# A change to a kernel

A Trainium2 kernel in Tile for eight cores. Each change is traced through the code before it is run; then its result is given, and at the end why.

## The inputs

From the reference program:

~~~python
D_MODEL = 2048
BATCH = 1
SEQ = 256
DEPTH = 1
N_MIXERS = 2
N_A_LAYERS = (DEPTH + N_MIXERS - 1) // N_MIXERS
N_B_LAYERS = DEPTH // N_MIXERS
HGRN_EXPAND = 128
HGRN_HEADS = D_MODEL // HGRN_EXPAND
HGRN_KEY_DIM = HGRN_HEADS * HGRN_EXPAND
HGRN_HEAD_V = D_MODEL // HGRN_HEADS
CHUNK = 64
CONV_WIDTH = 3
FFN_DIM = 5632
EPS = 1e-6
kernel_name = "bidir_hgrn2_shortconv_convffn_hybrid"
_drawn_inputs = setup_float32
def setup_float32(seed: int = 0) -> dict:
    key = jax.random.key(0)
    ks = jax.random.split(key, 16)
    D, K, F = D_MODEL, HGRN_KEY_DIM, FFN_DIM
    nrm = lambda k, shape, scale: jax.random.normal(k, shape, jnp.float32) * scale
    return {
        "x": nrm(ks[0], (BATCH, SEQ, D), 1.0),
        "hgrn_w_in": nrm(ks[1], (N_A_LAYERS, D, 3 * K + 2 * D), D ** -0.5),
        "hgrn_w_out": nrm(ks[2], (N_A_LAYERS, D, D), D ** -0.5),
        "hgrn_gnorm": 1.0 + nrm(ks[3], (N_A_LAYERS, HGRN_HEAD_V), 0.02),
        "hgrn_lower_bounds": nrm(ks[4], (2, N_A_LAYERS, K), 1.0),
        "sconv_w_in": nrm(ks[5], (N_B_LAYERS, D, 3 * D), D ** -0.5),
        "sconv_w_conv": nrm(ks[6], (N_B_LAYERS, CONV_WIDTH, D), CONV_WIDTH ** -0.5),
        "sconv_w_out": nrm(ks[7], (N_B_LAYERS, D, D), D ** -0.5),
        "ffn_w_in": nrm(ks[8], (DEPTH, D, 2 * F), D ** -0.5),
        "ffn_w_conv": nrm(ks[9], (DEPTH, CONV_WIDTH, 2 * F), CONV_WIDTH ** -0.5),
        "ffn_w_out": nrm(ks[10], (DEPTH, F, D), F ** -0.5),
        "norm_pre_mix": 1.0 + nrm(ks[11], (DEPTH, D), 0.02),
        "norm_post_mix": 1.0 + nrm(ks[12], (DEPTH, D), 0.02),
        "norm_pre_ffn": 1.0 + nrm(ks[13], (DEPTH, D), 0.02),
        "norm_post_ffn": 1.0 + nrm(ks[14], (DEPTH, D), 0.02),
    }
def setup_float32(seed=0):
    import zlib
    import numpy as np
    out = dict(_drawn_inputs(seed))
    spreads = {}
    factors = {'hgrn_gnorm': 3.392, 'norm_post_mix': 3.532, 'norm_pre_ffn': 3.352, 'norm_post_ffn': 4.829}
    for name, (base, spread) in spreads.items():
        noise = np.random.default_rng([zlib.crc32(name.encode()), seed]).standard_normal(out[name].shape)
        drawn = base * np.exp(spread * noise) if base else spread * noise
        out[name] = __import__('jax').numpy.asarray(drawn.astype(out[name].dtype))
    for name, factor in factors.items():
        out[name] = (out[name] * factor).astype(out[name].dtype)
    return out
def setup_inputs():
    return {k: jnp.asarray(v).astype(jnp.bfloat16) for k, v in setup_float32(0).items()}
~~~

## The kernel

This version passes the check below. Parts that the changes do not touch are left out, as marked.

~~~python
import contextlib
import dataclasses
import ml_dtypes
import numpy as np
import concourse.bass as bass
import concourse.tile as tile
from concourse import mybir
BF = mybir.dt.bfloat16
F32 = mybir.dt.float32
AF = mybir.ActivationFunctionType
ALU = mybir.AluOpType
AX = mybir.AxisListType
GROUPS = [list(range(8))]
D = 2048
SEQ = 256
FFN = 5632
FL = FFN // 8
EPS = 1e-6
BIG = 1e19
HALVES = ((0, 129), (129, 127))
NJ = (65, 127)
JS = (2, 1)
LEVELS = ((0, 0), (1, 1), (2, 2), (3, 3), (5, 4), (6, 5), (7, 6))
NWARM = 7
HOLDS = ((), (17,), (21,), (19,))
def input_shard_spec():
    cores = ("core_a", "core_b", "hbm")
    return {
        "hgrn_w_out": (None, None, cores),
        "ffn_w_out": (None, None, cores),
        "norm_post_mix": (None, cores),
        "norm_post_ffn": (None, cores),
    }
# ... lines 34 to 36 left out
    def fill(slot, h, parity):
        for col in range(128):
            blk = col // h
            lo, hi = blk * h, blk * h + h
            odd = (blk % 2) if parity is None else parity
            out[(t >= lo) & (t <= col) if odd else (t > col) & (t < hi), slot, col] = 1.0
# ... lines 43 to 65 left out
def _parity_table():
    p = np.zeros((8, 128, 2), np.float32)
    for r in range(8):
        p[r, :, 0] = r % 2
        p[r, :, 1] = 1 - r % 2
    return p
def kernel(tc: tile.TileContext, ins: dict, outs: list) -> None:
# ... lines 73 to 86 left out
    with (
        tc.tile_pool(name="const", bufs=1) as cst,
        tc.tile_pool(name="keep", bufs=1) as kp,
        tc.psum_pool(name="banks", bufs=1) as pp,
    ):
        turns = {}
        def bank(b, shape, dt, name):
            if not isinstance(b, int):
                turns[b] = turns.get(b, -1) + 1
                b = b[turns[b] % len(b)]
            return pp.tile(shape, dt, name=name, tag=f"bank{b}")
        ET = mybir.EngineType
        TR, DB, ZB, XB = (6, 7), (4, 5, 1), (3, 0, 4, 5, 1, 2), (6, 7, 4, 3, 5)
        ident = cst.tile([128, 128], BF, name="ident")
        rowsA = cst.tile([16, 128], BF, name="rowsA")
        rowsN = cst.tile([16, 128], BF, name="rowsN")
        rowsB = cst.tile([5, 128], BF, name="rowsB")
        rowsC = cst.tile([6, FL], BF, name="rowsC")
        segt = cst.tile([128, 2, 9, 128], BF, name="segt")
        mskt = cst.tile([128, 5 * 32 + 256], BF, name="mskt")
        nwb = cst.tile([128, 256], BF, name="nwb")
        par = cst.tile([128, 2], F32, name="par")
        epst = cst.tile([128, 1], F32, name="epst")
        dmask = cst.tile([128, 128], F32, name="dmask")
        mean1 = cst.tile([128, 1], BF, name="mean1")
        mean2 = cst.tile([128, 1], BF, name="mean2")
        onesb = cst.tile([128, 128], BF, name="onesb")
        onesf = cst.tile([128, 128], F32, name="onesf")
        zero = cst.tile([128, 512], BF, name="zero")
        colsA = cst.tile([128, 16], F32, name="colsA")
        colsN = cst.tile([128, 16], F32, name="colsN")
        colsB = cst.tile([128, 5], F32, name="colsB")
        w12 = cst.tile([128, 2], F32, name="w12")
        cols2 = cst.tile([128, 7, 6], F32, name="cols2")
        colsm = cst.tile([128, 3], F32, name="colsm")
        xT = kp.tile([128, 16, SEQ], BF, name="xT")
        xoT = kp.tile([128, 2, SEQ], BF, name="xoT")
        wO1 = kp.tile([128, 16, 256], BF, name="wO1")
        wFA = kp.tile([128, 16, 2, 384], BF, name="wFA")
        wFB = kp.tile([128, 16, 2, 320], BF, name="wFB")
        wFm = kp.tile([128, 16, 2, 64], BF, name="wFm")
        wG = kp.tile([128, 8, 5, 256], BF, name="wG")
        wG2 = kp.tile([128, 4, 256], BF, name="wG2")
        malls = [kp.tile([128, 2, 8, (T + 1) // 2 * 2], BF, name=f"mall{hf}") for hf, (_, T) in enumerate(HALVES)]
        stalls = [kp.tile([128, 8, 8], F32, name=f"stall{hf}") for hf in range(2)]
        stalla = kp.tile([128, 8, 2], F32, name="stalla")
        msta = kp.tile([128, 2], F32, name="msta")
        msts = [kp.tile([128, 2, 4], F32, name=f"mst{hf}") for hf in range(2)]
        mms = [kp.tile([128, 2, (T + 1) // 2 * 2], BF, name=f"mm{hf}") for hf, (_, T) in enumerate(HALVES)]
        sps = [kp.tile([128, 2, 4, T], BF, name=f"sp{hf}") for hf, (_, T) in enumerate(HALVES)]
        YS = (((0, 130), (128, 128)), ((0, 66), (66, 64), (128, 128)))
        yall = [[kp.tile([128, 8, n], BF, name=f"yall{hd}{i}") for i, (_, n) in enumerate(YS[hd])] for hd in range(2)]
        def rsqrt(dst, src, scale=1.0):
            return nc.scalar.activation(dst, src, AF.Abs_reciprocal_sqrt, scale=scale, bias=epst[0 : src.shape[0], :])
        def table(name):
            tc.keep_in_program_order(nc.scalar.preload_act_table_set(name))
        RSQRT = "abs_reciprocal_sqrt_and_small"
        xv = x2d.rearrange("(g p) d -> p g d", p=128)
        wv = w_in.rearrange("(c p) (s n) -> p c s n", p=128, s=5)
        def stat_mm(pst, hf, ct, ks, first):
            t0, T = HALVES[hf]
            nj = NJ[hf]
            for j in range(JS[hf]):
                lo = 0 if j == 0 else T - nj
                for k in ks:
                    nc.tensor.matmul(pst[0:nj, j, k : k + 1], sps[hf][:, ct, k, lo : lo + nj], (mean2 if k == 1 else mean1)[:], start=first and j == 0 and k == ks[0], stop=ct == 1, skip_group_check=True)
        def ffw(c, j):
            if j < 10:
                w, k = (wFA, j % 5) if j % 5 < 3 else (wFB, j % 5 - 3)
                return w[:, c, j // 5, k * 128 : k * 128 + 128]
            return wFm[:, c].rearrange("p s n -> p (s n)")
        def pair(jj):
            return (jj, jj + 5) if jj < 5 else (10,)
        T0 = HALVES[0][1]
        PARTS = ((0, 66), (66, T0 - 66))
        TA = T0
        pbs, bs = [], [kp.tile([128, TA], F32, name="b0")]
        def input_term(k, cs):
            for c in cs:
                if c == 0:
                    pbs.append(bank(4, [128, 136], F32, f"pb{k}"))
                nc.tensor.matmul(pbs[k][:, 0:TA], ffw(c, pair(k)[1]), xT[:, c, 0:TA], start=c == 0, stop=c == 15, skip_group_check=True)
        with tc.tile_pool(name="stage1", bufs=1) as s1:
            E = [[s1.tile([128, 3, n, 256], BF, name=f"E{i}{p}") for p, n in enumerate((4, 5))] for i in range(2)]
            wA = s1.tile([128, 16, 2, 256], BF, name="wA")
            wB = s1.tile([128, 16, 256], BF, name="wB")
            wC = s1.tile([128, 16, 2, 256], BF, name="wC")
            wCf = wC[:].rearrange("p c s n -> p (c s n)").rearrange("p (a g n) -> p a g n", a=2, g=2)
            xr = [wCf[:, 0, g, :] for g in range(2)]
            def load_x(eng, lo, n):
                eng.dma_start(wCf[:, 0, :, lo * 256 : (lo + n) * 256], xv[:, :, lo * 256 : (lo + n) * 256])
            def load_w(dst, s, i):
                nc.sync.dma_start(dst, wv[:, 4 * i : 4 * i + 4, s, bass.ds(pid * 256, 256)])
# ... lines 180 to 198 left out
            def hold(i, ins):
                tc.add_manual_dep(wfd[i].ins, ins.ins.name, sync_edge, reason="exchange first")
# ... lines 201 to 216 left out
            def pick(ap, h, odd):
                return ap.rearrange("p d (b two h) -> p d b two h", two=2, h=h)[:, :, :, odd, :]
# ... lines 219 to 228 left out
            xw0 = s1.tile([128, 16, SEQ], BF, name="xw0")
            ssqh = cst.tile([128, 2, 2], F32, name="ssqh")
            ssq0 = cst.tile([128, 2], F32, name="ssq0")
            r0 = cst.tile([128, 2], F32, name="r0")
            nr0 = cst.tile([128, 2], F32, name="nr0")
            wAf = wA[:].rearrange("p c s n -> p (c s n)")
            wBf = wB[:].rearrange("p c n -> p (c n)")
            L = wAf[:, 0:1024].rearrange("p (g n) -> p g n", g=2)
# ... lines 237 to 240 left out
            S = [s1.tile([128, 3, 256], BF, name=f"S{i}") for i in range(2)]
            dgr = s1.tile([128, 2, 128], BF, name="dgr")
            r0b = s1.tile([128, 256], F32, name="r0b")
            kd = s1.tile([128, 2, 256], BF, name="kd")
            AT = wBf[:, 1024:2048].rearrange("p (a b c) -> p a b c", a=2, b=2)
            spread = [s1.tile([128, 2, 4, 32], BF, name=f"spread{i}") for i in range(2)]
            comp = s1.tile([128, 2, 2, 32], BF, name="comp")
            sq = [s1.tile([128, 256], BF, name=f"sq{i}") for i in range(2)]
            rs = [scr[:, 2048 + 256 * i : 2304 + 256 * i] for i in range(2)]
            yt = [scr[:, 256 * i : 256 * i + 256] for i in range(2)]
            ysb = [s1.tile([128, SEQ], BF, name=f"ysb{i}") for i in range(2)]
            with tc.tile_pool(name="tmp", bufs=2) as tp:
                pw = bank(0, [128, 512], F32, "pw")
                for i in range(NWARM):
                    nc.tensor.matmul(pw[:], zero[:, 0:128], zero[:], start=True, stop=True)
                pf = [bank(1 + g, [128, 512], F32, f"pf{g}") for g in range(2)]
                def gates(cs):
                    for c in cs:
                        for g in range(2):
                            nc.tensor.matmul(pf[g][:], xw0[:, c, g * 128 : g * 128 + 128], wA[:, c].rearrange("p s n -> p (s n)"), start=c == 0, stop=c == 15)
                region = contextlib.ExitStack()
                region.enter_context(tc.manual_schedule(engines={ET.PE, ET.Activation, ET.DVE}))
                if True:
                    pts = []
                    def turn(k):
                        pt = bank(XB, [128, 2, 256], BF, "pt")
                        pts.append(pt)
                        for cc in range(2):
                            for g in range(2):
                                c = 2 * k + cc
                                nc.tensor.transpose(pt[:, cc, g * 128 : g * 128 + 128], xr[g][:, c * 128 : c * 128 + 128], ident[:])
                    def scaled_x(dst, cols, k):
                        for cc in range(2):
                            c = 2 * k + cc
                            nc.vector.tensor_scalar(dst[:, c, :], pts[k][:, cc, :], cols[:, c : c + 1], None, mult)
                    def columns(dst, rows, n):
                        p = bank(0, [128, 16], BF, "pr")
                        nc.tensor.transpose(p[:, 0:n], rows[:], ident[0:n, 0:n])
                        nc.vector.tensor_copy(dst[:], p[:, 0:n])
# ... lines 280 to 326 left out
                for i in range(16, len(wfd)):
                    tc.add_manual_dep(wfd[i].ins, wfd[i - (4 if i < 23 else 6 if i < 32 else 3)].ins.name, sync_edge, reason="short queue")
                es = {}
                def proj(dst, w, lo, hi):
                    for i in range(lo, hi):
                        c, hd = i // 2, i % 2
                        nc.tensor.matmul(dst[:, hd, :], w(c)[:, hd * 128 : hd * 128 + 128], xw0[:, c, :], start=i == 0, stop=c == 15, skip_group_check=True)
                def work():
                    for i in range(32):
                        nc.tensor.matmul(pg[:, i % 2, :], wC[:, i // 2, 1, (i % 2) * 128 : (i % 2) * 128 + 128], xw0[:, i // 2, :], start=i == 0, stop=i // 2 == 15, skip_group_check=True)
                        yield 2
                    for hd in range(2):
                        for g in range(2):
                            if g == 0 or hd:
                                pv = bank(((2, 2), (1, 2))[hd][g], [128, 2, 128], F32, f"pv{hd}{g}")
                            for c in range(16):
                                nc.tensor.matmul(pv[:, g, :], xw0[:, c, g * 128 : g * 128 + 128], wC[:, c, 0, hd * 128 : hd * 128 + 128], start=c == 0 and (g == 0 or hd == 1), stop=c == 15, skip_group_check=True)
                                if c == 15:
                                    vs_ready.append((hd, g, pv))
                                yield 1
                vs_ready = []
                def scaled_v():
                    for hd, g, pv in vs_ready:
                        nc.scalar.mul(vs[:, g, hd * 128 : hd * 128 + 128], pv[:, g, :], r0[:, g : g + 1])
                    vs_ready.clear()
                left = [128]
                def fill(n, it=[]):
                    n = max(0, min(n, left[0]))
                    left[0] -= n
                    if not it:
                        it.append(work())
                    while n > 0:
                        n -= next(it[0])
                def scaled(i, ps):
                    zz, e = (scr[:, k : k + 512].rearrange("p (h n) -> p h n", h=2) for k in (512 * i, 2048 + 512 * i))
                    nc.vector.tensor_mul(zz, ps[:], r0b[:].unsqueeze(1).to_broadcast([128, 2, 256]))
                    return zz, e
                def silu_q():
                    zz, e = es["q"] = scaled(0, pq)
                    nc.scalar.activation(e, zz, AF.Exp, scale=-1.0)
                    nc.vector.tensor_scalar(e, e, BIG, 1.0, ALU.min, add)
                def Ev(hd, slot):
                    return E[hd][slot > 3][:, :, slot - 4 * (slot > 3), :]
                def decay(hd, i):
                    part, d, g = i // 4, i // 2 % 2, i % 2
                    lo, n = (4 + g, 4) if part else (1, 3)
                    pd = bank(DB, [128, 4, 128], F32, "pd")
                    nc.tensor.matmul(pd[:, 0:n], L[:, g, d * 256 + hd * 128 : d * 256 + hd * 128 + 128], segt[:, d, lo : lo + n, :], start=True, stop=True)
                    nc.scalar.activation(E[hd][part][:, 2 - 2 * d, lo - 4 * part : lo - 4 * part + n, g * 128 : g * 128 + 128], pd[:, 0:n], AF.Exp, scale=-1.0)
                def keys(hd):
                    pk = bank(TR, [128, 2, 256], BF, "pk")
                    for d in range(2):
                        for g in range(2):
                            nc.tensor.transpose(pk[:, 1 - d, g * 128 : g * 128 + 128], kr[:, g, d * 256 + hd * 128 : d * 256 + hd * 128 + 128], ident[:])
                    nc.vector.tensor_copy(S[hd][:, 0:3:2, :], pk[:])
                    nc.gpsimd.tensor_add(kd[:, hd, :], S[hd][:, 0, :], S[hd][:, 2, :])
                def queries(hd):
                    zz, e = es["q"]
                    nc.vector.tensor_mul(S[hd][:, 1, :], zz[:, hd], e[:, hd])
                def nearest(hd):
                    row = [128, 2, 256]
                    qb = S[hd][:, 1:2, :].to_broadcast(row)
                    v = Ev(hd, 0)
                    for odd in range(2):
                        nc.gpsimd.tensor_copy(pick(v[:, 1:2, :], 1, odd), pick(S[hd][:, 2 - 2 * odd : 3 - 2 * odd, :], 1, odd))
                    nc.vector.tensor_mul(v[:, 0:3:2, :], S[hd][:, 0:3:2, :], qb)
                    nc.vector.tensor_sub(v[:, 0:3:2, :], qb, v[:, 0:3:2, :])
                def fold(hd, part):
                    for slot, lvl in LEVELS[1:4] if part == 0 else LEVELS[4:]:
                        h = 1 << lvl
                        eng = nc.gpsimd if slot in (6, 7) else nc.vector
                        for odd in range(2):
                            o = slice(odd, odd + 2) if h < 32 else slice(0, 3, 2)
                            eng.tensor_mul(pick(Ev(hd, slot)[:, o, :], h, odd), pick(Ev(hd, slot)[:, 0:3:2, :], h, odd), pick(S[hd][:, 1 - odd : 3 - odd, :], h, odd))
                    if part:
                        for slot, odd in ((4, 0), (8, 1)):
                            c = odd * 128
                            nc.vector.tensor_mul(Ev(hd, slot)[:, 0:3:2, c : c + 128], Ev(hd, slot)[:, 0:3:2, c : c + 128], S[hd][:, 1 - odd : 3 - odd, c : c + 128])
                def near(hd):
                    pc = bank(3 + hd, [128, 2, 5, 32], F32, "pc")
                    for g in range(2):
                        for j in range(4):
                            o = g * 128 + j * 32
                            for lvl, slot in enumerate((0, 1, 2, 3, 5)):
# ... lines 411 to 414 left out
                                v = dataclasses.replace(v, ap=ap)
                                nc.tensor.matmul(pc[32 * j : 32 * j + 32, g, lvl, :], Ev(hd, slot)[:, 1, o : o + 32], v, start=True, stop=True, skip_group_check=True, tile_position=(0, 32 * j))
                    return pc
                def near_sum(hd, pc):
                    prod = tp.tile([128, 2, 5, 32], BF, name="prod", tag="prod")
                    nc.vector.tensor_mul(prod[:], pc[:], mskt[:, 0:160].rearrange("p (l t) -> p l t", t=32).unsqueeze(1).to_broadcast([128, 2, 5, 32]))
                    with nc.allow_low_precision("masked terms, one per row"):
                        nc.vector.tensor_reduce(comp[:, hd], prod[:].rearrange("p g l t -> p g t l"), AX.X, add)
                    nc.vector.tensor_mul(spread[hd][:], comp[:, hd].unsqueeze(2).to_broadcast([128, 2, 4, 32]), mskt[:, 288:416].rearrange("p (j t) -> p j t", j=4).unsqueeze(1).to_broadcast([128, 2, 4, 32]))
                def far(hd):
                    pa = bank(5 - 2 * hd, [128, 2, 256], F32, "pa")
                    for g in range(2):
                        o = g * 128
                        nc.tensor.matmul(pa[:, g, o : o + 128], kd[:, hd, o : o + 128], S[hd][:, 1, o : o + 128], start=True, stop=True, skip_group_check=True)
                    nc.tensor.matmul(pa[:, 0, 128:256], Ev(hd, 4)[:, 2, 0:128], Ev(hd, 8)[:, 2, 128:256], start=True, stop=True, skip_group_check=True)
                    nc.tensor.matmul(pa[:, 1, 0:128], Ev(hd, 8)[:, 0, 128:256], Ev(hd, 4)[:, 0, 0:128], start=True, stop=True, skip_group_check=True)
                    for slot, h in ((7, 64), (6, 32)):
                        for g in range(2):
                            for lo in range(0, 128, 2 * h):
                                hi = lo + h
                                o = g * 128
                                nc.tensor.matmul(pa[lo:hi, g, o + hi : o + hi + h], Ev(hd, slot)[:, 2, o + lo : o + hi], Ev(hd, slot)[:, 2, o + hi : o + hi + h], start=True, stop=True, skip_group_check=True, tile_position=(0, lo))
                                nc.tensor.matmul(pa[hi : hi + h, g, o + lo : o + hi], Ev(hd, slot)[:, 0, o + hi : o + hi + h], Ev(hd, slot)[:, 0, o + lo : o + hi], start=True, stop=True, skip_group_check=True, tile_position=(0, hi))
                    return pa
                def far_copy(hd, pa):
                    nc.scalar.copy(AT[:, hd].rearrange("p a b -> p (a b)")[:, 128:384], pa[:].rearrange("p a b -> p (a b)")[:, 128:384])
                def far_sum(hd, pa):
                    paf = pa[:].rearrange("p a b -> p (a b)")
                    af = AT[:, hd].rearrange("p a b -> p (a b)")
                    ad = af.rearrange("p (a b) -> p a b", b=128)[:, 0:4:3, :]
                    pd_ = paf.rearrange("p (a b) -> p a b", b=128)[:, 0:4:3, :]
                    nc.vector.tensor_mul(ad, pd_, mskt[:, 160:288].unsqueeze(1).to_broadcast([128, 2, 128]))
                    nc.vector.tensor_add(ad, ad, spread[hd][:].rearrange("p g j t -> p g (j t)"))
                def heads_out(hd, sg, cs=slice(0, 256)):
                    nc.tensor.matmul(po[hd][:, cs], vs[:, sg, hd * 128 : hd * 128 + 128], AT[:, hd, sg, cs], start=sg == 0, stop=sg == 1, skip_group_check=True)
                def head_square(hd, cs=slice(0, 256)):
                    nc.scalar.activation(sq[hd][:, cs], po[hd][:, cs], AF.Square, scale=128**-0.5)
                def head_gate(hd, cs=slice(0, 256)):
                    nc.vector.scalar_tensor_tensor(yt[hd][:, cs], po[hd][:, cs], colsB[:, 4:5], Gt[:, hd, cs], mult, mult)
                def head_mean(hd, pn, cs=slice(0, 256)):
                    nc.tensor.matmul(pn[:, cs], onesb[:], sq[hd][:, cs], start=True, stop=True)
                def send_y(hd, i):
                    lo, n = YS[hd][i]
                    ya = yall[hd][i][:]
                    last = i == len(YS[hd]) - 1
                    y0 = 130 if last else lo
                    yi = nc.vector.tensor_mul(ysb[hd][:, y0 : lo + n], yt[hd][:, y0 : lo + n], rs[hd][:, y0 : lo + n])
                    for k in HOLDS[hd] if last else ():
                        hold(k, yi)
                    with tc.collective(replica_groups=GROUPS, shared_outs=[ya], sems=1, stream=f"y{hd}{i}") as cc:
                        inc = cc.remote_dma_broadcast_einops(ya, ysb[hd][:, lo : lo + n], remote_sem=cc.sems[0], repeat="R p t -> S p R t")
                        cc.wait_inc(cc.sems[0], inc, acquire=[ya])
                YC = (slice(0, 130), slice(130, 256))
                with region:
                    pq = bank(3, [128, 2, 256], F32, "pq")
                    prb = bank(6, [128, 256], F32, "prb")
                    for g in range(2):
                        nc.tensor.matmul(prb[:, g * 128 : g * 128 + 128], onesb[:], dgr[:, g, :], start=True, stop=True, skip_group_check=True)
                    ev = [scr[:, 512 * g : 512 * g + 512] for g in range(2)]
                    uv = [scr[:, 1024 + 512 * g : 1536 + 512 * g] for g in range(2)]
# ... lines 475 to 545 left out
                    fill(10)
                    scaled_v()
                    pn = bank(TR, [128, 256], F32, "pn")
                    head_mean(0, pn)
                    rsqrt(rs[0], pn[:])
                    fill(14)
                    scaled_v()
                    far_sum(1, pa1)
                    head_gate(0)
                    for i in range(2):
                        send_y(0, i)
                    heads_out(1, 0)
                    input_term(0, range(0, 7))
                    for cs in YC:
                        heads_out(1, 1, cs)
                    for cs in YC:
                        head_square(1, cs)
                    for cs in YC:
                        head_gate(1, cs)
                    input_term(0, range(7, 16))
                    for i, cs in enumerate(YC):
                        pn = bank(TR, [128, 256], F32, "pn")
                        head_mean(1, pn, cs)
                        rsqrt(rs[1][:, cs], pn[:, cs])
                    pr2 = bank(0, [128, 7, 8], BF, "pr2")
                    for j in range(7):
                        lo = j * 128 if j < 6 else 576
                        n = min(128, FL - lo)
                        nc.tensor.transpose(pr2[0:n, j, 0:6], rowsC[:, lo : lo + n], ident[0:6, 0:6])
                    for k in range(3):
                        send_y(1, k)
                    nc.scalar.copy(bs[0][:], pbs[0][:, 0:TA])
                    nc.vector.tensor_copy(cols2[:, 0:5, :], pr2[:, 0:5, 0:6])
                    nc.vector.tensor_copy(colsm[0:64, :], pr2[0:64, 5, 0:6:2])
                    nc.vector.tensor_copy(colsm[64:128, :], pr2[64:128, 6, 1:6:2])
        with (
            tc.tile_pool(name="stage2", bufs=1) as s2,
            tc.tile_pool(name="tmp2", bufs=2) as tp,
        ):
            x1o = s2.tile([128, 2, SEQ], BF, name="x1o")
            z = s2.tile([128, 11, SEQ + 2], BF, name="z")
            acts, aalls = [], []
            for hf, (t0, T) in enumerate(HALVES):
                acts.append(s2.tile([128, 6, 128], BF, name=f"act{hf}"))
                aalls.append(s2.tile([128, 8, 6, 128], BF, name=f"aall{hf}"))
            if True:
                mws = [s2.tile([128, 2, T], BF, name=f"mw{hf}") for hf, (_, T) in enumerate(HALVES)]
                pms = [[bank(((1, 2), (3, 0))[hf][ct], [128, 136], F32, f"pm{hf}") for ct in range(2)] for hf in range(2)]
                def mview(hf):
                    return malls[hf][:, :, :, 0 : HALVES[hf][1]].rearrange("p h r t -> p r h t")
                def warm(n):
                    pw = bank(TR, [128, 512], F32, "pw")
                    for i in range(n):
                        nc.tensor.matmul(pw[:], zero[:, 0:128], zero[:], start=True, stop=True)
                def wout(head, hf, ct, rs=range(8), part=None):
                    t0, T = HALVES[hf]
                    ya, lo, a, n = yall[head][-1 if hf else 0], hf, 0, T
                    if part is not None:
                        ya, (a, n) = yall[1][part], PARTS[part]
                    for r in rs:
                        nc.tensor.matmul(pms[hf][ct][:, a : a + n], wO1[:, 2 * r + head, ct * 128 : ct * 128 + 128], ya[:, r, lo : lo + n], start=head + r == 0, stop=head == 1 and r == 7, skip_group_check=True)
                firsts, ahead = [], []
                def payload(hf, ct):
                    T = HALVES[hf][1]
                    msg = mms[hf][:, ct, 0:T]
                    if ct == 0:
                        firsts.append(nc.vector.tensor_scalar(msg, pms[hf][ct][:, 0:T], w12[:, ct : ct + 1], None, mult))
                    else:
                        late = nc.scalar.mul(msg, pms[hf][ct][:, 0:T], w12[:, ct : ct + 1])
                        tc.add_manual_dep(late.ins, (firsts[hf] if hf else ahead[0]).ins.name, sync_edge, reason="message order")
                def send_m(hf, ct, n):
                    mm, mall = mms[hf][:, ct : ct + n], malls[hf][:, ct : ct + n]
                    with tc.collective(replica_groups=GROUPS, shared_outs=[mall], sems=1, stream=f"m{hf}{ct}") as cc:
                        inc = cc.remote_dma_broadcast_einops(mall, mm, remote_sem=cc.sems[0], repeat="R p c t -> S p c R t")
                        cc.wait_inc(cc.sems[0], inc, acquire=[mall])
                def square(hf, ct):
                    pm = pms[hf][ct][:, 0 : HALVES[hf][1]]
                    nc.scalar.activation(sps[hf][:, ct, 0, :], pm, AF.Square)
                def weigh(hf, ct):
                    pm, wp = pms[hf][ct][:, 0 : HALVES[hf][1]], colsB[:, ct : ct + 1]
                    if ct == 0:
                        return nc.vector.tensor_scalar(mws[hf][:, ct, :], pm, wp, None, mult)
                    else:
                        nc.scalar.mul(mws[hf][:, ct, :], pm, wp)
                def cross(hf, ct):
                    t0, T = HALVES[hf]
                    sp, mw = sps[hf], mws[hf]
                    nc.vector.tensor_mul(sp[:, ct, 2, :], mw[:, ct, :], mw[:, ct, :])
                    nc.vector.tensor_mul(sp[:, ct, 1, :], mw[:, ct, :], xoT[:, ct, t0 : t0 + T])
                psts = {}
                def stats(hf, ks=range(4)):
                    psts[hf] = bank(TR, [128, 2, 4], F32, "pst")
                    for ct in range(2):
                        stat_mm(psts[hf], hf, ct, ks, ct == 0)
                def share(hf, early=False):
                    nj = NJ[hf]
                    mst, pst, stall = msts[hf], psts[hf], stalls[hf]
                    if early:
                        mi = nc.vector.tensor_copy(msta[0:nj], pst[0:nj, :, 0])
                        ahead.append(mi)
                        for i in HOLDS[3]:
                            hold(i, mi)
                        msg, stall = msta[:], stalla
                    else:
                        k0 = 1 - hf
                        mi = nc.vector.tensor_copy(mst[0:nj, 0 : JS[hf], k0:], pst[0:nj, 0 : JS[hf], k0:])
                        for i in () if hf else HOLDS[2]:
                            hold(i, mi)
                        msg = mst[:].rearrange("p j k -> p (j k)")
                    with tc.collective(replica_groups=GROUPS, shared_outs=[stall[:]], sems=1, stream=f"s{hf}{early}") as cc:
                        inc = cc.remote_dma_broadcast_einops(stall[:], msg, remote_sem=cc.sems[0], repeat="R p t -> S p R t")
                        cc.wait_inc(cc.sems[0], inc, acquire=[stall[:]])
                h2s, r2s = [], []
                st_, rr_, dg1_, dg2_, r1b_ = [], [], [], [], []
                for hf, (t0, T) in enumerate(HALVES):
                    J, nj = JS[hf], NJ[hf]
                    st_.append(s2.tile([nj, J, 4], F32, name=f"st{hf}"))
                    rr_.append(s2.tile([nj, 2, J], F32, name=f"rr{hf}"))
                    dg1_.append(s2.tile([nj, J, nj], BF, name=f"dg1{hf}"))
                    dg2_.append(s2.tile([nj, J, nj], BF, name=f"dg2{hf}"))
                    r1b_.append(s2.tile([128, T], BF, name=f"r1b{hf}"))
                    r2s.append(s2.tile([128, T], F32, name=f"r2{hf}"))
                    h2s.append(s2.tile([128, 16, T], BF, name=f"h2{hf}"))
                def full_sum(hf):
                    nj = NJ[hf]
                    k0 = 1 - hf
                    return nc.vector.tensor_reduce(st_[hf][0:nj, :, k0:], stalls[hf][0:nj].rearrange("p r (j k) -> p j k r", j=2)[:, 0 : JS[hf], k0:], AX.X, add)
                def norm_a(hf):
                    t0, T = HALVES[hf]
                    nj = NJ[hf]
                    st, rr, dg1 = st_[hf], rr_[hf], dg1_[hf]
                    if hf == 0:
                        nc.vector.tensor_reduce(st[0:nj, :, 0], stalla[0:nj].rearrange("p r j -> p j r"), AX.X, add)
                    else:
                        full_sum(hf)
                    diag(dg1, hf, st[:, :, 0])
                    if hf:
                        rsqrt(rr[0:nj, 0, :], st[0:nj, :, 0])
                def diag(dg, hf, v):
                    nj = NJ[hf]
                    for j in range(JS[hf]):
                        nc.scalar.activation(dg[0:nj, j, 0:nj], dmask[0:nj, 0:nj], AF.Abs_reciprocal_sqrt, bias=v[0:nj, j : j + 1])
                def spread_out(hf, dg, ones):
                    t0, T = HALVES[hf]
                    nj = NJ[hf]
                    pb = bank(TR, [128, T], F32, "pb")
                    for j in range(JS[hf]):
                        lo = 0 if j == 0 else T - nj
                        nc.tensor.matmul(pb[:, lo : lo + nj], ones[0:nj, :], dg[0:nj, j, 0:nj], start=True, stop=True, skip_group_check=True)
                    return pb
                def norm_a2(hf):
                    pb = spread_out(hf, dg1_[hf], onesb)
                    if hf == 0:
                        first_piece(pb)
                    nc.scalar.copy(r1b_[hf][:], pb[:])
                def first_piece(pb):
                    for c in range(2):
                        nc.vector.tensor_mul(h2s[0][:, c, :], mview(0)[:, 0, c, :], pb[:])
                    for c in range(2):
                        nc.vector.tensor_add(h2s[0][:, c, :], h2s[0][:, c, :], xT[:, c, 0:T0])
                def norm_b(hf):
                    nj = NJ[hf]
                    st, rr = st_[hf], rr_[hf]
                    q1, q2 = rr[0:nj, 0, :], rr[0:nj, 1, :]
                    if hf == 0:
                        rsqrt(q1, st[0:nj, :, 0])
                        full_sum(0)
                    nc.gpsimd.tensor_mul(q2, st[0:nj, :, 2], q1)
                    nc.gpsimd.tensor_add(q2, q2, st[0:nj, :, 1])
                    nc.gpsimd.tensor_mul(q2, q2, q1)
                    nc.gpsimd.tensor_add(q2, q2, st[0:nj, :, 3])
                    diag(dg2_[hf], hf, rr[:, 1, :])
                def piece(hf, r, n, rb=None):
                    t0, T = HALVES[hf]
                    hv = h2s[hf][:, 2 * r : 2 * r + 2 * n, :]
                    nc.vector.tensor_mul(hv.rearrange("p (r h) t -> p r h t", h=2), mview(hf)[:, r : r + n], (rb or r1b_[hf])[:].unsqueeze(1).unsqueeze(1).to_broadcast([128, n, 2, T]))
                    nc.vector.tensor_add(hv, hv, xT[:, 2 * r : 2 * r + 2 * n, t0 : t0 + T])
                def resid(hf):
                    t0, T = HALVES[hf]
                    nc.gpsimd.tensor_mul(x1o[:, :, t0 : t0 + T], mws[hf][:], r1b_[hf][:].unsqueeze(1).to_broadcast([128, 2, T]))
                    nc.gpsimd.tensor_add(x1o[:, :, t0 : t0 + T], x1o[:, :, t0 : t0 + T], xoT[:, :, t0 : t0 + T])
                def norm_c(hf):
                    t0, T = HALVES[hf]
                    nj = NJ[hf]
                    pb = spread_out(hf, dg2_[hf], onesb)
                    nc.scalar.copy(r2s[hf][:], pb[:])
                def mixed(i):
                    nc.scalar.copy(wFm[:, 4 * i : 4 * i + 4], wFB[:, 4 * i : 4 * i + 4, :, 256:320])
                def tap(j, t):
                    return cols2[:, j % 5, 2 * t + j // 5 : 2 * t + j // 5 + 1] if j < 10 else colsm[:, t : t + 1]
                def glue(hf, jj):
                    js, a0 = pair(jj), hf * 128
                    n = len(js)
                    a = acts[hf]
                    cv = [tp.tile([128, 2, 128], BF, name=f"cv{t}", tag=f"cv{t}", bufs=3) for t in range(3)]
                    for i, j in enumerate(js):
                        for t in range(2):
                            nc.scalar.mul(cv[t][:, i, :], z[:, j, a0 + t : a0 + t + 128], tap(j, t))
                        nc.vector.tensor_scalar(cv[2][:, i, :], z[:, j, a0 + 2 : a0 + 130], tap(j, 2), None, mult)
                    nc.vector.tensor_add(cv[0][:, 0:n], cv[0][:, 0:n], cv[1][:, 0:n])
                    nc.vector.tensor_add(cv[0][:, 0:n], cv[0][:, 0:n], cv[2][:, 0:n])
                    s = tp.tile([128, 128], BF, name="sg", tag="sg", bufs=3)
                    if jj < 5:
                        nc.scalar.activation(s[:], cv[0][:, 0, :], AF.Silu)
                        nc.gpsimd.tensor_mul(a[:, jj, :], s[:], cv[0][:, 1, :])
                    else:
                        nc.scalar.activation(s[64:128, :], cv[0][0:64, 0, :], AF.Silu)
                        for i in range(2):
                            nc.vector.scalar_tensor_tensor(a[64 * i : 64 * i + 64, 5, :], s[64:128, :], par[64:128, 1 - i : 2 - i], cv[0][64:128, 0, :], mult, mult)
                def send(hf, j0, j1):
                    a, al = acts[hf], aalls[hf]
                    with tc.collective(replica_groups=GROUPS, shared_outs=[al[:, :, j0:j1, :]], sems=1, stream=f"a{hf}{j0}") as cc:
                        inc = cc.remote_dma_broadcast_einops(al[:, :, j0:j1, :], a[:, j0:j1, :], remote_sem=cc.sems[0], repeat="R p j t -> S p R j t")
                        cc.wait_inc(cc.sems[0], inc, acquire=[al[:, :, j0:j1, :]])
                def scale_rows(hf, jj, pz):
                    t0, T = HALVES[hf]
                    js = pair(jj)
                    n = len(js)
                    nc.vector.tensor_mul(z[:, js[0] : js[-1] + 1 : 5, 1 + t0 : 1 + t0 + T], pz[:, 0:n, 0:T], r2s[hf][:].unsqueeze(1).to_broadcast([128, n, T]))
                def up(hf, jj):
                    T = HALVES[hf][1]
                    pz = bank(ZB, [128, 2, 136], F32, "pz")
                    for i, j in enumerate(pair(jj)):
                        for c in range(16):
                            nc.tensor.matmul(pz[:, i, 0:T], ffw(c, j), h2s[hf][:, c, :], start=c + i == 0, stop=c == 15, skip_group_check=True)
                    scale_rows(hf, jj, pz)
                    glue(hf, jj)
                order = contextlib.ExitStack()
                order.enter_context(tc.manual_schedule(engines={ET.PE}))
                with tc.manual_schedule(engines={ET.Activation, ET.DVE}):
                    for ct in range(2):
                        wout(0, 0, ct)
                    wout(0, 1, 0, range(3))
                    wout(1, 0, 0, part=0)
                    wout(1, 0, 0, part=1)
                    payload(0, 0)
                    send_m(0, 0, 1)
                    square(0, 0)
                    for k in range(2):
                        wout(1, 0, 1, part=k)
                    square(0, 1)
                    weigh(0, 0)
                    wout(0, 1, 0, range(3, 8))
                    wout(0, 1, 1, range(5))
                    stats(0, range(1))
                    share(0, True)
                    wout(0, 1, 1, range(5, 8))
                    weigh(0, 1)
                    payload(0, 1)
                    send_m(0, 1, 1)
                    for ct in range(2):
                        cross(0, ct)
                    wout(1, 1, 0)
                    wout(1, 1, 1)
                    payload(1, 0)
                    norm_a(0)
                    payload(1, 1)
                    send_m(1, 0, 2)
                    for ct in range(2):
                        weigh(1, ct)
                    cross(1, 0)
                    for ct in range(2):
                        square(1, 1 - ct)
                    pa = bank(5, [128, 2, 136], F32, "pa0")
                    def mixer_term(ct, rs):
                        for r in rs:
                            nc.tensor.matmul(pa[:, 1, 0:TA], ffw(2 * r + ct, pair(0)[1]), mview(0)[:, r, ct, 0:TA], start=ct + r == 0, stop=ct == 1 and r == 7, skip_group_check=True)
                    mixer_term(0, range(8))
                    stats(0, range(1, 4))
                    nc.vector.memset(z[:, :, 0 : SEQ + 2 : SEQ + 1], 0.0)
                    norm_a2(0)
                    cross(1, 1)
                    share(0)
                    mixer_term(1, range(8))
                    pz = [bank(1 + k, [128, 2, 136], F32, "pz") for k in range(2)]
                    def part(cs):
                        for c in cs:
                            nc.tensor.matmul(pa[:, 0, 0:T0], ffw(c, pair(0)[0]), h2s[0][:, c, :], start=False, stop=c == 15, skip_group_check=True)
                            for k in range(2):
                                for i, j in enumerate(pair(1 + k)):
                                    nc.tensor.matmul(pz[k][:, i, 0:T0], ffw(c, j), h2s[0][:, c, :], start=c + i == 0, stop=c == 15, skip_group_check=True)
                    piece(0, 1, 1)
                    part(range(0, 2))
                    psts[1] = bank(TR, [128, 2, 4], F32, "pst")
                    for ks in (range(1, 4), range(1)):
                        for ct in range(2):
                            stat_mm(psts[1], 1, ct, ks, ct == 0 and len(ks) > 1)
                    piece(0, 2, 2)
                    share(1)
                    part(range(2, 4))
                    part(range(4, 8))
                    piece(0, 4, 2)
                    norm_b(0)
                    piece(0, 6, 2)
                    norm_a(1)
                    part(range(8, 13))
                    norm_c(0)
                    part(range(13, 15))
                    norm_a2(1)
                    norm_b(1)
                    table("silu_and_others")
                    part(range(15, 16))
                    za = s2.tile([128, TA], F32, name="za")
                    nc.vector.tensor_mul(za[:], pa[:, 1, 0:TA], r1b_[0][:, 0:TA])
                    nc.vector.tensor_mul(z[:, 0, 1 : 1 + T0], pa[:, 0, 0:T0], r2s[0][:])
                    nc.vector.tensor_add(za[:], za[:], bs[0][:])
                    nc.vector.tensor_mul(z[:, 5, 1 : 1 + TA], za[:], r2s[0][:, 0:TA])
                    for k in range(2):
                        scale_rows(0, 1 + k, pz[k])
                    for k in range(2):
                        piece(1, 4 * k, 4)
                    for i in range(4):
                        mixed(i)
                with order:
                    for jj in range(3):
                        glue(0, jj)
                    resid(0)
                    resid(1)
                    send(0, 0, 3)
                    up(0, 3)
                    up(0, 4)
                    norm_c(1)
                    up(0, 5)
                    send(0, 3, 6)
                    a5s = [s2.tile([128, 4, 128], BF, name=f"a5{hf}") for hf in range(2)]
                    def merge(hf):
                        nc.vector.tensor_add(a5s[hf][:], aalls[hf][:, 0:8:2, 5, :], aalls[hf][:, 1:8:2, 5, :])
                    for jj in range(3):
                        up(1, jj)
                    x1r = s2.tile([128, 2, 256], BF, name="x1r")
                    x1all = s2.tile([128, 8, 2, 256], BF, name="x1all")
                    for g in range(2):
                        px = bank(TR, [128, 2, 128], BF, "px")
                        for ct in range(2):
                            nc.tensor.transpose(px[:, ct, :], x1o[:, ct, g * 128 : g * 128 + 128], ident[:])
                        nc.vector.tensor_copy(x1r[:, g, :], px[:].rearrange("p a b -> p (a b)"))
                    with tc.collective(replica_groups=GROUPS, shared_outs=[x1all[:]], sems=1, stream="x1") as cc:
                        inc = cc.remote_dma_broadcast_einops(x1all[:], x1r[:], remote_sem=cc.sems[0], repeat="R p g t -> S p R g t")
                        cc.wait_inc(cc.sems[0], inc, acquire=[x1all[:]])
                    send(1, 0, 3)
                    merge(0)
                    for jj in range(3, 6):
                        up(1, jj)
                    send(1, 3, 6)
                table(RSQRT)
                fins = [s2.tile([128, 2, 8, 65], F32, name=f"fin{hf}") for hf in range(2)]
                fms = s2.tile([128, 1], F32, name="fms")
                fss = s2.tile([128, 8, 1], F32, name="fss")
                bias = [s2.tile([128, 1], F32, name=f"bias{hf}") for hf in range(2)]
                r3s = [s2.tile([128, 1], F32, name=f"r3{hf}") for hf in range(2)]
                ov = out[0].rearrange("(g p) (r n) -> p g r n", p=128, r=8)
                def down(hf, cs, pf2, js):
                    al = aalls[hf]
                    for j in js:
                        for r in range(8 if j < 5 else 4):
                            if j < 5:
                                nc.tensor.matmul(pf2[:], al[:, r, j, :], wG[:, r, j, cs], start=j + r == 0, stop=False)
                            else:
                                nc.tensor.matmul(pf2[:], a5s[hf][:, r, :], wG2[:, r, cs], start=False, stop=r == 3)
                def ship(buf, msg, name, pat):
                    with tc.collective(replica_groups=GROUPS, shared_outs=[buf], sems=1, stream=name) as cc:
                        inc = cc.remote_dma_broadcast_einops(buf, msg, remote_sem=cc.sems[0], repeat=pat)
                        cc.wait_inc(cc.sems[0], inc, acquire=[buf])
                def power(hf, cs, pf2):
# ... lines 910 to 913 left out
                    msg = s2.tile([128, 1 + w], F32, name=f"msg{hf}{cs.start}")
                    fin = fins[hf][:, n]
                    jk = tp.tile([128, 128], BF, name="jk", tag="jk")
# ... lines 917 to 919 left out
                    if last:
                        tc.add_manual_dep(sqi.ins, sent[-1].ins.name, sync_edge, reason="message order")
# ... lines 922 to 925 left out
                def first_sum(hf):
                    v = fins[hf][:, 0 : 1 + hf, :, 0:1]
                    fs = nc.vector.tensor_reduce(bias[hf][:], v.rearrange("p n r o -> p (n r o)") if hf == 0 else v, AX.XYZW if False else AX.XYZ, add) if hf else nc.vector.tensor_reduce(bias[hf][:], fins[hf][:, 0, :, 0:1].rearrange("p r o -> p (r o)"), AX.X, add)
                    nc.vector.tensor_scalar(bias[hf][:], bias[hf][:], EPS, None, add)
                    for o in outs0[1:] if hf else ():
                        tc.add_manual_dep(o.ins, fs.ins.name, sync_edge, reason="exchange first")
                def finish(hf):
                    r3 = r3s[hf]
                    nc.vector.tensor_reduce(r3[:], (fss[:] if hf else fins[hf][:, 1, :, 0:1]).rearrange("p r o -> p (r o)"), AX.X, add)
                    nc.scalar.activation(r3[:], r3[:], AF.Abs_reciprocal_sqrt, bias=bias[hf][:])
                def combine(hf, between, final):
                    r3 = r3s[hf]
                    ob = tp.tile([128, 8, 256], BF, name="ob", tag="ob")
                    def scaled(eng, lo, hi):
                        eng(ob[:, lo:hi, :].rearrange("p r (n t) -> p n r t", n=2), fins[hf][:, :, lo:hi, 1:65].bitcast(BF), r3[:])
                    vmul = lambda o, i, sc: nc.vector.tensor_scalar(o, i, sc, None, mult)
                    def plus(eng, lo, hi):
                        eng.tensor_add(ob[:, lo:hi, :], ob[:, lo:hi, :], x1all[:, lo:hi, hf, :])
                    def store(lo, hi):
                        outs0.append(nc.sync.dma_start(ov[:, hf, lo:hi, :], ob[:, lo:hi, :]))
# ... lines 946 to 963 left out
                PR = ((4, 6), (6, 7))
                def residual():
                    pcs = [bank(TR, [128, 2, 256], F32, "pcs") for _ in range(2)]
                    for i, rows in enumerate((slice(4, 6), slice(6, 8))):
                        nc.tensor.matmul(pcs[i][:], ident[:], x1all[:, rows, 1, :], start=True, stop=False, skip_group_check=True)
                    return pcs
                def combine_last(pcs):
                    r3 = r3s[1]
                    ob = tp.tile([128, 8, 256], BF, name="ob", tag="ob")
                    dgo = s2.tile([128, 128], BF, name="dgo")
                    fv1 = fins[1][:, :, :, 1:65].bitcast(BF)
                    obv = ob[:].rearrange("p r (n t) -> p n r t", n=2)
                    def store(lo, hi, eng=nc.sync):
                        return tc.keep_in_program_order(eng.dma_start(ov[:, 1, lo:hi, :], ob[:, lo:hi, :]))
                    nc.vector.tensor_scalar(dgo[:], ident[:], r3[:], None, mult)
                    for i, (lo, hi) in enumerate(PR):
                        for n in range(2):
                            nc.tensor.matmul(pcs[i][:, 0 : hi - lo, 128 * n : 128 * n + 128], dgo[:], fv1[:, n, lo:hi, :], start=False, stop=n == 1, skip_group_check=True)
                        if i == 1:
                            nc.tensor.matmul(pcs[1][:, 1, 128:256], dgo[:], fv1[:, 1, 7, :], start=False, stop=True, skip_group_check=True)
                    x1v = x1all[:, :, 1, :].rearrange("p r (n t) -> p n r t", n=2)
                    nc.gpsimd.tensor_scalar(obv[:, 0, 7, :], fv1[:, 0, 7, :], r3[:], None, mult)
# ... lines 986 to 997 left out
                with tc.manual_schedule(engines={ET.PE, ET.Activation, ET.DVE}):
                    outs0 = []
                    c0 = [slice(0, 128), slice(128, 256)]
                    c1 = [slice(0, 128), slice(128, 192), slice(192, 256)]
                    pf2 = [bank(TR, [128, 128], F32, "pf2") for _ in c0]
                    for js in (range(5), range(5, 6)):
                        for cs, pf in zip(c0, pf2):
# ... lines 1005 to 1018 left out
~~~

## The check

Each version is built for the chip and then run in the instruction-level simulator with its race detector on. The run must end, and the outputs must be finite and agree with the reference within bounds. A version can fail by a data race, a semaphore race, a deadlock, NaN or inf, wrong values, a read of memory that it has not written, or a refusal by the build. The simulator fills memory that was never written with NaN and refuses most reads of bytes that still belong to an earlier tile. Tile gives a tile its slot at its first write; tiles of one tag take their slots in the order in which the code first writes them, while other ready work may be reordered; a deadlock over slots is found when the kernel is built. The race detector takes semaphore waits and drains, with what follows from them, as order. Queue order serves between TensorE's matmuls and transposes, except in the row-tile case below; on another engine it does not order a compute instruction's write after an earlier compute instruction's read, whatever the distance. It also counts as data races, when nothing orders them, two engines on one PSUM bank and 32-partition quadrant, reads included; two matmuls from different row tiles of one tiling mode into one bank and quadrant; and two Pool instructions in which different Q7 cores both read or both write the same 16 partitions, the cores being counted from each operand's start partition. A wait on an engine's compute instruction covers its earlier compute instructions. Most reads of SBUF or PSUM bytes last written under another tensor's name are refused, padding included.

## Change 1, to the kernel above

~~~diff
--- before.py
+++ after.py
@@ -797,8 +797,8 @@
                         cross(0, ct)
                     wout(1, 1, 0)
                     wout(1, 1, 1)
+                    norm_a(0)
                     payload(1, 0)
-                    norm_a(0)
                     payload(1, 1)
                     send_m(1, 0, 2)
                     for ct in range(2):
@@ -811,9 +811,10 @@
                         for r in rs:
                             nc.tensor.matmul(pa[:, 1, 0:TA], ffw(2 * r + ct, pair(0)[1]), mview(0)[:, r, ct, 0:TA], start=ct + r == 0, stop=ct == 1 and r == 7, skip_group_check=True)
                     mixer_term(0, range(8))
-                    stats(0, range(1, 4))
                     nc.vector.memset(z[:, :, 0 : SEQ + 2 : SEQ + 1], 0.0)
+                    stats(0, range(1, 2))
                     norm_a2(0)
+                    stats(0, range(2, 4))
                     cross(1, 1)
                     share(0)
                     mixer_term(1, range(8))
~~~

### Trace

1. Diff, hunk by hunk.
 - Hunk 1: `norm_a(0)` goes ahead of `payload(1, 0)`. It touches `stalla`, `st_[0]`, `dg1_[0]`, `dmask`, and `pms[1][0]`/`mms[1]` by order only.
 - Hunk 2: `stats(0, range(1, 4))` becomes `stats(0, range(1, 2))` before `norm_a2(0)` and `stats(0, range(2, 4))` after it. The `z` memset now precedes the first of these. Touched: `psts[0]`, tag rotation TR = (6, 7), `sps[0]`, and `msts[0]` through `share(0)`.

2. Hunk 1: can the moved wait deadlock? `norm_a(0)` begins with a VectorE `tensor_reduce` of `stalla`, which needs every core's early `share(0, True)`. That copy and its broadcast come before `weigh(0, 1)`, so well before the reduce on every core. `payload(1, 0)` on VectorE now waits behind it, but nothing in the early share needs `payload(1, 0)`. `payload(1, 1)` on ScalarE depends on `firsts[1]`, which still comes after `firsts[0]` and before it in program order. On ScalarE the two `diag` activations stay ahead of `payload(1, 1)`, as before. No cycle arises.

3. Does hunk 1 alter data? `diag` reads `dmask` and `st[:, :, 0]`, both independent of `pms[1]`. `payload(1, 0)` still reads finished `wout` sums. This hunk costs only time.

4. The memset move: it writes columns 0 and 257 of `z` on VectorE and keeps its place ahead of `first_piece`. The `stats` matmuls are on TensorE and do not touch `z`. Closed.

5. Hunk 2: do both `stats` calls fill one tile? The body opens with `psts[hf] = bank(TR, [128, 2, 4], F32, "pst")`, so each call makes a new tile and replaces the dictionary entry. Let the early `stats(0, range(1))` be TR turn n.
 - Old order: n+1 is the k=1..3 tile, n+2 is `pb`, n+3 is `psts[1]`.
 - New order: n+1 is the k=1 tile (call it P), n+2 is `pb`, n+3 is the k=2,3 tile (call it Q), n+4 is `psts[1]`.
 TR has two banks, so P and Q take the same bank, under different tile names.

6. Writes run by hand. For P, `ks = range(1, 2)`: first trip ct=0, j=0, k=1 writes `P[0:65, 0, 1]` with start=True; then j=1, k=1 writes `P[0:65, 1, 1]`; ct=1 accumulates both. For Q, `ks = range(2, 4)`: ct=0, j=0, k=2 starts on `Q[0:65, 0, 2]`, then k=3; j=1 writes k=2, 3 with lo = 129-65 = 64; ct=1 ends with k=3, j=1. No matmul writes `Q[:, :, 1]`.

7. Who reads column 1? `share(0)` takes `pst = psts[0]`, now Q, with k0 = 1-0 = 1, and issues `nc.vector.tensor_copy(mst[0:nj, 0 : JS[hf], k0:], pst[0:nj, 0 : JS[hf], k0:])`. It reads `Q[0:65, 0:2, 1:4]`, bytes 4-15 and 20-31. Bytes 4-7 and 20-23 are column 1, unwritten under Q.

8. Could physical placement rescue it? P lies in the same bank at the same offsets, and the Trainium skill's PSUM page says `first_mm` clears written-bits, not data, so the cross sum would physically remain there. aside, the check refuses most reads of bytes last written under another tensor's name, and a plain VectorE copy's is such a read. P was never read and its last access is its own matmul, so Q may take the slot, and columns 1 still carry P's name. The copy meets that rule on every schedule, since no instruction writes `Q[:, :, 1]` anywhere.

9. Remaining places: does the shifted rotation deadlock? Q needs P released, both on TensorE. `psts[1]` at n+4 now waits for the `pb` readers, `first_piece` and the `r1b_` copy, both earlier in program order. `norm_c(0)` at n+5 waits for `share(0)`, also earlier. `norm_a2(1)` at n+6 waits for the `share(1)` copy, issued before it. Later uses only swap 6 and 7. No cycle is found.

10. PSUM conflicts: P and Q share a bank while `pb` is in the other, so `pb`'s readers on VectorE and ScalarE do not meet Q's matmuls. VectorE reads Q after the matmuls through a tracked dependency. No race.

11. Weighing: the movement of `norm_a(0)` is harmless. The split `stats` leaves the k=1 sum in an abandoned tile, and `share(0)` copies an unwritten column of its successor. This is certain, and it comes before the sum could spread through `stalls[0]` into `norm_b(0)`. The forecast is a refused read of another tile's bytes; NaN would be the form only if that refusal did not apply.

Verdict before the run: it reads memory that it has not written, or goes out of bounds (chance of passing: 3 in 100).

### Result

The version read memory that it had not written, or went out of bounds.

~~~text
concourse.bass_interp.WorkerFailure: Worker process crashed during simulation: 1 (exit code 1), 3 (exit code 1), 5 (exit code 1), 6 (exit code 1), 7 (exit code 1)
Worker 1 raised RuntimeError: Attempt to read data for psum tensor pst_1115 (id: 59) accessed memory that's potentially conflicting with
- pst_1102 (line 97, id: 57)
(The other workers' errors are in this exception's `raised`, and on stderr.)
~~~

## Trying a fix

Steps 5 to 7 found this. In the message, pst_1115 (id 59) is the tile being read, their Q; pst_1102 (id 57, allocated at line 97) is P, the abandoned k=1 tile. The repair tried puts both parts in one tile without changing their order.

~~~diff
--- before.py
+++ after.py
@@ -815,5 +815,6 @@
                     stats(0, range(1, 2))
                     norm_a2(0)
-                    stats(0, range(2, 4))
+                    for ct in range(2):
+                        stat_mm(psts[0], 0, ct, range(2, 4), False)
                     cross(1, 1)
                     share(0)
~~~

`share(0)` then reads columns 1 to 3 of one tile, all written for both `j`. The k=1 start clears the bank's bits for 65 rows, so columns 2 and 3 overwrite first and accumulate at ct=1, as `psts[1]` does. TR returns to its old turns, with `pb` in the other bank. The remaining risk is an ordering fault from the moved `norm_a(0)` that the crash hid; none is visible. Chance of passing: 93 in 100.

The patched version passed the check.

The run confirms the one-tile repair. It is a cure: `share(0)` now finds all it copies under one name, nothing of the change is given up, and the code shows no other place to mend. The forecast's "clears the bank's bits for 65 rows" is too small: the clear covers three whole quadrants, 96 partitions. The moves of `norm_a(0)` and the `z` memset were not run alone, and the patched version was not run on a chip.

## Why change 1 failed

The rule stated with the check decides the case: most reads of bytes last written under another tensor's name are refused, and the copy in `share(0)` is such a read. Before the change, `stats(0, range(1, 4))` made one `bank` call and put all the columns that `share(0)` copies into that tile.

A chip would likely be unharmed (not run): both tiles occupy the same bank and offsets, nothing writes column 1 between them, and the PSUM skill page says `first_mm` clears bits only. Only the checker objects.

The trace in hindsight. The forecast was right. Steps 5 to 7 decided it, and they hold on recount.

Step 11 is false where it says "NaN would be the form only if that refusal did not apply": those bytes hold the first tile's finite cross sum, as step 8 found, so by the code the values would be right without the refusal.

The patched version keeps the moved `norm_a(0)` and its run ended, so the finding of no deadlock in step 2 is borne out in the simulator.

To carry over. When one call that fills a PSUM tile is split into two, check whether the helper allocates the tile itself, and that every column its later reader copies is written under the tile that reader holds.
